# A change to a kernel

A Trainium2 kernel in Tile for eight cores. Each change is traced through the code before it is run; then its result is given, and at the end why.

## The inputs

From the reference program:

~~~python
D_MODEL = 1024
BATCH = 1
SEQ = 2048
DEPTH = 1
CHUNK = 64
Q_BLOCK = 128
MEM_LEN = 256
EPS = 1e-6
MLA_HEADS = 4
MLA_Q_RANK = 256
MLA_KV_RANK = 128
MLA_NOPE = 64
MLA_ROPE = 32
MLA_V = 128
ROPE_THETA = 10000.0
FOX_HEADS = 4
FOX_DIM = 64
CHK_HEADS = 4
CHK_DIM = 64
CHK_LEFT = 8
BAND = (CHK_LEFT + 1) * CHUNK
REL_MAX = 128
REL_SIZE = (CHUNK - 1) + REL_MAX + 1
A_WIDTH = MLA_HEADS * MLA_V
B_WIDTH = FOX_HEADS * FOX_DIM
C_WIDTH = CHK_HEADS * CHK_DIM
MIX_WIDTH = A_WIDTH + B_WIDTH + C_WIDTH
IN_SIZES = (MLA_Q_RANK, MLA_KV_RANK, MLA_ROPE,
            B_WIDTH, B_WIDTH, B_WIDTH, FOX_HEADS,
            C_WIDTH, C_WIDTH, C_WIDTH)
IN_WIDTH = sum(IN_SIZES)
IN_SPLIT_POINTS = tuple(int(v) for v in np.cumsum(IN_SIZES)[:-1])
CROSS_HEADS = 4
CROSS_DIM = 128
CROSS_WIDTH = CROSS_HEADS * CROSS_DIM
FFN_HIDDEN = ((-(-(8 * D_MODEL) // 3) + 255) // 256) * 256
kernel_name = 'hybrid_mla_fox_chunkrel_block'
_drawn_inputs = setup_float32
def setup_float32(seed: int = 0) -> dict:
    key = jax.random.key(0)
    ks = jax.random.split(key, 24)
    def nrm(k, shape, fan_in):
        return jax.random.normal(k, shape, jnp.float32) * (fan_in ** -0.5)
    def gain(k, shape):
        return 1.0 + 0.05 * jax.random.normal(k, shape, jnp.float32)
    L = DEPTH
    return {
        'x': jax.random.normal(ks[0], (BATCH, SEQ, D_MODEL), jnp.float32),
        'mem': jax.random.normal(ks[1], (BATCH, MEM_LEN, D_MODEL), jnp.float32),
        'norm_mix': gain(ks[2], (L, D_MODEL)),
        'w_in': nrm(ks[3], (L, D_MODEL, IN_WIDTH), D_MODEL),
        'q_norm': gain(ks[4], (L, MLA_Q_RANK)),
        'w_uq': nrm(ks[5], (L, MLA_Q_RANK, MLA_HEADS * (MLA_NOPE + MLA_ROPE)), MLA_Q_RANK),
        'kv_norm': gain(ks[6], (L, MLA_KV_RANK)),
        'w_ukv': nrm(ks[7], (L, MLA_KV_RANK, MLA_HEADS * (MLA_NOPE + MLA_V)), MLA_KV_RANK),
        'f_bias': jax.random.uniform(ks[8], (L, FOX_HEADS), jnp.float32, minval=1.0, maxval=4.0),
        'rel_bias': 0.3 * jax.random.normal(ks[9], (L, CHK_HEADS, REL_SIZE), jnp.float32),
        'out_norm': gain(ks[10], (L, MIX_WIDTH)),
        'w_o': nrm(ks[11], (L, MIX_WIDTH, D_MODEL), MIX_WIDTH),
        'norm_cross': gain(ks[12], (L, D_MODEL)),
        'norm_mem': gain(ks[13], (L, D_MODEL)),
        'w_cq': nrm(ks[14], (L, D_MODEL, CROSS_WIDTH), D_MODEL),
        'w_ckv': nrm(ks[15], (L, D_MODEL, 2 * CROSS_WIDTH), D_MODEL),
        'w_co': nrm(ks[16], (L, CROSS_WIDTH, D_MODEL), CROSS_WIDTH),
        'norm_ffn': gain(ks[17], (L, D_MODEL)),
        'w_gu': nrm(ks[18], (L, D_MODEL, 2 * FFN_HIDDEN), D_MODEL),
        'w_down': nrm(ks[19], (L, FFN_HIDDEN, D_MODEL), FFN_HIDDEN),
        'final_norm': gain(ks[20], (D_MODEL,)),
    }
def setup_float32(seed=0):
    import zlib
    import numpy as np
    out = dict(_drawn_inputs(seed))
    spreads = {}
    factors = {'norm_cross': 8.0, 'norm_mem': 8.0, 'norm_ffn': 8.0}
    for name, (base, spread) in spreads.items():
        noise = np.random.default_rng([zlib.crc32(name.encode()), seed]).standard_normal(out[name].shape)
        drawn = base * np.exp(spread * noise) if base else spread * noise
        out[name] = jnp.asarray(drawn.astype(out[name].dtype))
    for name, factor in factors.items():
        out[name] = (out[name] * factor).astype(out[name].dtype)
    return out
def setup_inputs():
    return {k: jnp.asarray(v).astype(jnp.bfloat16) for k, v in setup_float32(0).items()}
~~~

## The kernel

This version passes the check below. Parts that the changes do not touch are left out, as marked.

~~~python
from contextlib import ExitStack
import ml_dtypes
import numpy as np
import concourse.bass as bass
from concourse import mybir
from concourse.replica_groups import get_cc_xor_peer_info
F16, BF, F32 = mybir.dt.float16, mybir.dt.bfloat16, mybir.dt.float32
ACT = mybir.ActivationFunctionType
OP = mybir.AluOpType
AX = mybir.AxisListType.X
GROUPS = [list(range(8))]
EPS = 1e-6
NEG = -1.0e30
S = 2048
D = 1024
FQ, FK, FV, FL, CQ, CK, CV = 416, 672, 928, 1184, 1188, 1444, 1700
HID = 2816
NF = HID // 128
G_CROSS, G_FFN, G_OUT, G_N = 0, 8, 16, 24
def input_shard_spec():
    eight = ("core_a", "core_b", "hbm")
    return {"x": (None, eight, None), "w_ckv": (None, None, eight)}
def _constants():
# ... lines 24 to 29 left out
    def pack(diag):
        m = np.stack([np.stack([diag, allbad]), np.stack([none, diag])])
        return np.where(m, NEG, 0.0).transpose(0, 2, 1, 3)
    kf = 127 - np.arange(128)[:, None]
    strips = []
# ... lines 35 to 51 left out
    tri = (k <= q).astype(np.float32)
    return masks, np.ascontiguousarray(rope), np.ascontiguousarray(cst), tri
def kernel(tc, ins, outs):
    nc = tc.nc
# ... lines 56 to 67 left out
    ext_d = nc.dram_tensor("ext_scratch", [1024], BF)
# ... lines 69 to 73 left out
    def pa(name):
        return psum.tile([128, 1024], F32, name=name, tag="a", bufs=2)
    def pbank(name, tag):
        return psum.tile([128, 512], F32, name=name, tag=tag, bufs=2)
    def pb(name):
        turn[0] += 1
        return pbank(name, "bc"[turn[0] % 2])
    def pt(name):
        turn[0] += 1
        return psum.tile([128, 8, 128], F16, name=name, tag="bc"[turn[0] % 2], bufs=2)
    mm = nc.tensor.matmul
    act = nc.scalar.activation
    dve, pool = nc.vector, nc.gpsimd
    wz = per.tile([128, 512], F16, name="wz")
    dve.memset(wz[:], 0.0)
    wps = psum.tile([128, 512], F32, name="wps", tag="b", bufs=2)
    def busy(n, tile_):
        for _ in range(n):
            mm(tile_, wz[:, 0:128], wz[:], start=True, stop=True)
    busy(13, wps[:])
    x_t = per.tile([128, 2, D], BF, name="x_t")
    xr = ins["x"][0].rearrange("(b p) d -> p b d", p=128)
    nc.sync.dma_start(out=x_t[:, 0, :], in_=xr[:, 0, :])
    cst = per.tile([128, 256], F16, name="cst")
# ... lines 98 to 100 left out
    gmr = per.tile([19, 128], BF, name="gmr")
    for nm, o in (("norm_mix", 0), ("q_norm", 8), ("kv_norm", 10), ("norm_mem", 11)):
        n = ins[nm].shape[1] // 128
        nc.sync.dma_start(out=gmr[o : o + n, :], in_=ins[nm][0].rearrange("(k p) -> k p", p=128))
    stat = es.enter_context(tc.sbuf_pool(name="stat", bufs=2, side="left"))
    early = ExitStack()
    ep = early.enter_context(tc.sbuf_pool(name="early", bufs=1, side="left"))
    w_in = ep.tile([128, 8, 1956], BF, name="w_in")
    win_r = ins["w_in"][0].rearrange("(k p) n -> p k n", p=128)
    for k in range(5):
        nc.sync.dma_start(out=w_in[:, k, :], in_=win_r[:, k, :])
# ... lines 112 to 114 left out
    rope = per.tile([128, 256], F32, name="rope")
    fb = per.tile([128, 4], BF, name="fb")
    ext = per.tile([1, 1024], BF, name="ext")
    sel = per.tile([128, 4], F32, name="sel")
    mem_t = ep.tile([128, 2, D], BF, name="mem_t")
    nc.sync.dma_start(out=ext[:, 192:384], in_=ins["rel_bias"][0, bass.ds(head, 1), :])
    nc.sync.dma_start(out=w_in[:, 5, :], in_=win_r[:, 5, :])
    nc.sync.dma_start(out=mem_t[:], in_=ins["mem"][0].rearrange("(b p) d -> p b d", p=128))
    for k in range(6, 8):
        nc.sync.dma_start(out=w_in[:, k, :], in_=win_r[:, k, :])
    nc.sync.dma_start(out=fb[:], in_=ins["f_bias"][0:1, :].broadcast_to([128, 4]))
    nc.sync.dma_start(out=rope[64:128], in_=rope_d[:, bass.ds(pid * 256, 256)])
    pool.tensor_scalar(ext[:, 192:384], ext[:, 192:384], 8.0, None, OP.mult)
    pool.tensor_copy(ext[:, 0:192], ext[:, 192:193].to_broadcast([1, 192]))
    pool.tensor_copy(ext[:, 384:1024], ext[:, 383:384].to_broadcast([1, 640]))
    nc.sync.dma_start(out=ext_d[:].unsqueeze(0), in_=ext[:])
    grow = per.tile([G_N, 128], BF, name="grow")
    dve.memset(grow[:], 0.0)
    w_uq = ep.tile([128, 2, 4, 128], BF, name="w_uq")
    for k in range(2):
        nc.sync.dma_start(out=w_uq[:, k, :, 0:96], in_=ins["w_uq"][0, k * 128 : k * 128 + 128].rearrange("p (h n) -> p h n", h=4))
    w_ukv = ep.tile([128, 4, 192], BF, name="w_ukv")
    nc.sync.dma_start(out=w_ukv[:], in_=ins["w_ukv"][0].rearrange("p (h n) -> p h n", h=4))
    masks = per.tile([128, 1280], BF, name="masks")
    nc.sync.dma_start(out=masks[:], in_=masks_d[bass.ds(par, 1), :, :].rearrange("o k n -> (o k) n"))
    m_mla = masks[:, 0:256].rearrange("k (j q) -> k j q", j=2)
    m_fox = masks[:, 256:512].rearrange("k (j q) -> k j q", j=2)
    w_ckv = ep.tile([128, 8, 128], BF, name="w_ckv")
    nc.sync.dma_start(out=w_ckv[:], in_=ins["w_ckv"][0].rearrange("(k p) n -> p k n", p=128))
    nc.sync.dma_start(out=sel[:], in_=sel_d[bass.ds(pid, 1), :, :].rearrange("o k n -> (o k) n"))
    strip = per.tile([128, 6, 128], BF, name="strip")
# ... lines 146 to 148 left out
    tri = per.tile([128, 128], F32, name="tri")
    nc.sync.dma_start(out=tri[:], in_=tri_d[:, :])
    for nm, o in (("norm_cross", G_CROSS), ("norm_ffn", G_FFN)):
        n = ins[nm].shape[1] // 128
        nc.sync.dma_start(out=grow[o : o + n, :], in_=ins[nm][0].rearrange("(k p) -> k p", p=128))
    nc.sync.dma_start(out=grow[G_OUT : G_OUT + 4, :], in_=ins["out_norm"][0, 0:512].rearrange("(k p) -> k p", p=128))
    nc.sync.dma_start(out=grow[G_OUT + 4 : G_OUT + 8, 0:64], in_=ins["out_norm"][0, 512:768].rearrange("(k p) -> k p", p=64))
    nc.sync.dma_start(out=grow[G_OUT + 4 : G_OUT + 8, 64:128], in_=ins["out_norm"][0, 768:1024].rearrange("(k p) -> k p", p=64))
    eps = per.tile([128, 1], F32, name="eps")
    dve.memset(eps[:], EPS)
    one = per.tile([128, 1], F32, name="one")
    dve.memset(one[:], 1.0)
    mhalf = per.tile([128, 2], F32, name="mhalf")
    dve.memset(mhalf[:], -0.5)
    identb = per.tile([128, 128], BF, name="identb")
    dve.tensor_copy(identb[:], ident)
    ones16 = per.tile([128, 128], F16, name="ones16")
    pool.memset(ones16[:], 1.0)
    ones32 = per.tile([128, 128], F32, name="ones32")
    pool.memset(ones32[:], 1.0)
    o256 = per.tile([128, 128], BF, name="o256")
    pool.memset(o256[:], 1.0 / 256)
    o128 = per.tile([128, 128], BF, name="o128")
    pool.memset(o128[:], 1.0 / 128)
    o512 = per.tile([128, 128], BF, name="o512")
    pool.memset(o512[:], 1.0 / 512)
    obd = per.tile([128, 128], BF, name="obd")
    pool.memset(obd[:], 0.0)
    pool.memset(obd[0:64, 0:64], 1.0 / 256)
    pool.memset(obd[64:128, 64:128], 1.0 / 256)
    g = per.tile([128, G_N], F32, name="g")
    def rstd_of(ss):
        act(ss[:], ss[:], ACT.Ln, bias=eps[:], scale=1.0 / D)
        act(ss[:], ss[:], ACT.Exp, scale=-0.5)
    def rms_block(src, dst, junk, on_act=True):
        ss = stat.tile([128, 1], F32, name="ss", bufs=4)
        if on_act:
            act(junk, src, ACT.Square, accum_out=ss[:])
        else:
            dve.scalar_tensor_tensor(junk, src, 1.0, src, OP.mult, OP.mult, accum_out=ss[:])
        rstd_of(ss)
        dve.tensor_scalar(dst, src, ss[:], None, OP.mult)
    def transpose_block(src, dst, gain, b, tag=None, on_dve=((0, 5),)):
        tp = psum.tile([128, 8, 128], F16, name="tp%s" % (tag or ""), tag=tag, bufs=2) if tag else pt("tp")
        for k in range(8):
            nc.tensor.transpose(tp[:, k, :], src[:, k * 128 : (k + 1) * 128], ident)
        for lo, hi in on_dve:
            dve.tensor_tensor(
                dst[:, lo:hi, b * 128 : (b + 1) * 128],
                tp[:, lo:hi, :],
                gain[:, lo:hi].unsqueeze(2).to_broadcast([128, hi - lo, 128]),
                OP.mult,
            )
        for k in range(on_dve[-1][1], 8):
            nc.scalar.mul(dst[:, k, b * 128 : (b + 1) * 128], tp[:, k, :], gain[:, k : k + 1])
    wp_es = ExitStack()
    wp = wp_es.enter_context(tc.sbuf_pool(name="wp", bufs=1, side="right"))
    w_o = wp.tile([128, 8, D], BF, name="w_o")
    at_es = ExitStack()
    at = at_es.enter_context(tc.sbuf_pool(name="attn", bufs=1, side="right"))
    rc = at.tile([128, 8, 384], F16, name="rc")
    rf = at.tile([128, 8, 384], F16, name="rf")
    rv = [at.tile([128, 8, 130], F16, name="rv%d" % b) for b in range(2)]
    rm = at.tile([128, 8, 384], F16, name="rm")
    rmv = [at.tile([128, 8, 130], F16, name="rmv%d" % b) for b in range(2)]
    for t in (rc, rf):
        pool.memset(t[64:128], 8.0)
        pool.memset(t[64:128, :, 0:128], 0.0)
    pool.memset(rf[64:68, :, 0:128], 8.0)
    vf = at.tile([128, 16, 66], F16, name="vf")
    vc = at.tile([128, 16, 66], F16, name="vc")
    for t in (vf, vc):
        pool.memset(t[:, :, 64:66], 1.0)
    for t in rmv:
        pool.memset(t[:, :, 128:130], 1.0)
    sy = at.tile([128, 2, 8, 128], F16, name="sy")
    ry = at.tile([128, 2, 8, 128], F16, name="ry")
    kvr = per.tile([128, 8, 256], F16, name="kvr")
    junk = ep.tile([128, D], BF, name="junk")
    junk2 = ep.tile([128, D], BF, name="junk2")
    hn = ep.tile([128, 2, D], F16, name="hn", tag="hn")
    rms_block(x_t[:, 0, :], hn[:, 0, :], junk[:])
    rms_block(x_t[:, 1, :], hn[:, 1, :], junk2[:], on_act=False)
    gps = psum.tile([128, 64], BF, name="gps", tag="c", bufs=2)
    nc.tensor.transpose(gps[:, 0:19], gmr[:], identb[0:19, 0:19])
    gm = per.tile([128, 19], F32, name="gm")
    dve.tensor_copy(gm[:], gps[:, 0:19])
    hT = ep.tile([128, 8, 256], F16, name="hT")
# ... lines 237 to 244 left out
    mn = ep.tile([128, 2, D], F16, name="mn", tag="hn")
    mT = ep.tile([128, 8, 256], F16, name="mT")
    for b in range(2):
        rms_block(mem_t[:, b, :], mn[:, b, :], (junk, junk2)[b][:], on_act=(b == 0))
    wkr = ep.tile([128, 8, 64], BF, name="wkr")
    for k in range(8):
# ... lines 251 to 260 left out
        for t in order:
# ... lines 262 to 268 left out
            )
    pool.tensor_copy(w_uq[:, :, :, 96:112], w_uq[:, :, :, 80:96])
    pool.tensor_copy(w_uq[:, :, :, 112:128], w_uq[:, :, :, 64:80])
    ukn = ep.tile([128, 4, 64], BF, name="ukn")
    pool.tensor_copy(ukn[:], w_ukv[:, :, 0:64])
    pool.tensor_tensor(
        strip[:], strip[:], masks[:, 512:1280].rearrange("k (u q) -> k u q", u=6), OP.add
    )
    lsq = ep.tile([128, 3, 256], BF, name="lsq")
    act(lsq[:, 0:2], lat[:].rearrange("p (t n) -> p t n", t=2), ACT.Square)
    act(lsq[:, 2], lkf[:, 0:256], ACT.Square)
    z = ep.tile([128, 2, 4], F32, name="z")
    dve.tensor_tensor(
        z[:], lkf[:, 256:264].rearrange("t (b h) -> t b h", b=2), fb[:].unsqueeze(1).to_broadcast([128, 2, 4]), OP.add
    )
    sc = [ep.tile([64, 8, n], F16, name="sc%d" % n) for n in (128, 256)]
    sf = [ep.tile([64, 8, n], F16, name="sf%d" % n) for n in (128, 256)]
    sv = [ep.tile([128, 8, 130], F16, name="sv%d" % b) for b in range(2)]
    def evac_v(b, v):
        cp = (nc.scalar.copy, dve.tensor_copy)[b]
        for br in range(2):
            src = v[:, br * 256 : br * 256 + 256].rearrange("t (h d) -> t h d", h=4)
            cp(
                sv[b][:, :, br * 64 : br * 64 + 64].rearrange("t (h p) d -> t h p d", p=2),
                src.unsqueeze(2).to_broadcast([128, 4, 2, 64]),
            )
    def proj_v(b, v, ks=range(8)):
        for k in ks:
            lh = hT[:, k, b * 128 : (b + 1) * 128]
            mm(v[:, 0:256], lh, w_in[:, k, FV : FV + 256], start=(k == 0), stop=(k == 7), skip_group_check=True)
            mm(v[:, 256:512], lh, w_in[:, k, CV : CV + 256], start=False, stop=(k == 7), skip_group_check=True)
    def evac_qk(br, dst, cps_):
        for hp in range(2):
            for zz in range(2):
                h = 2 * hp + zz
                src = qk[br][zz * 64 : zz * 64 + 64, hp * 256 : hp * 256 + 256]
                cps_[0](dst[0][:, 2 * h : 2 * h + 2, :], src.rearrange("d (p t) -> d p t", p=2))
                src = qk[br][zz * 64 : zz * 64 + 64, 512 + hp * 256 : 512 + hp * 256 + 256]
                cps_[1](dst[1][:, 2 * h : 2 * h + 2, :], src.unsqueeze(1).to_broadcast([64, 2, 256]))
    kt = ep.tile([128, 2, 256], F32, name="kt")
    v0 = pbank("v0", "c")
# ... lines 310 to 317 left out
    lr = ep.tile([128, 512], F32, name="lr")
    act(lr[:], lss[:], ACT.Ln, bias=eps[:])
    act(lr[:], lr[:], ACT.Exp, scale=-0.5)
    za = ep.tile([128, 2, 4], F32, name="za")
# ... lines 322 to 326 left out
    zhi = ep.tile([128, 2, 4], F16, name="zhi")
    dve.tensor_copy(zhi[:], z[:])
    dve.tensor_tensor(z[:], z[:], zhi[:], OP.subtract)
    cn = ep.tile([128, 3, 256], F16, name="cn")
# ... lines 331 to 333 left out
            lr[:, (t // 2) * 256 : (t // 2) * 256 + 256], OP.mult, OP.mult,
        )
    evac_qk(1, sc, (dve.tensor_copy, dve.tensor_copy))
    evac_qk(0, sf, (nc.scalar.copy, nc.scalar.copy))
    v1 = pbank("v1", "c")
    proj_v(1, v1)
    for b in range(2):
        cp = (nc.scalar.copy, dve.tensor_copy)[b]
        for w, src in ((0, zhi), (1, z)):
            cp(sv[b][:, :, 128 + w : 129 + w].rearrange("t (h p) o -> t h p o", p=2), src[:, b, :].unsqueeze(2).unsqueeze(3).to_broadcast([128, 4, 2, 1]))
    evac_v(0, v0)
    evac_v(1, v1)
    A2A = "R P S F -> S P R F"
    def all_to_all(rounds):
        pairs = [p for r in rounds for p in r]
        with tc.collective(replica_groups=GROUPS, shared_outs=[d for d, _ in pairs], sems=len(pairs)) as cc:
            sems = iter(cc.sems)
            flying = []
            for r in rounds + [[]]:
                sent = []
                for d, s_ in r:
                    sem = next(sems)
                    sent.append((sem, cc.remote_dma_broadcast_einops(d, s_, remote_sem=sem, rearrange=A2A), d))
                for sem, inc_, d in flying:
                    cc.wait_inc(sem, inc_, acquire=[d])
                flying = sent
    all_to_all([
        [(rc[0:64, :, 0:128], sc[0][:]), (rc[0:64, :, 128:384], sc[1][:])],
        [(rf[0:64, :, 0:128], sf[0][:]), (rf[0:64, :, 128:384], sf[1][:])],
        [(rv[0][:], sv[0][:])],
        [(rv[1][:], sv[1][:])],
    ])
    sm = ep.tile([128, 8, 384], F16, name="sm")
    smv = [ep.tile([128, 8, 128], F16, name="smv%d" % b) for b in range(2)]
# ... lines 368 to 370 left out
    for h in range(4):
        for k in range(2):
            mm(uq[:, h * 256 : h * 256 + 256], w_uq[:, k, h, :], cn[:, k, :], start=(k == 0), stop=(k == 1))
    nc.scalar.copy(sm[0:64, :, 0:128], uq[0:64, :].rearrange("d (s t) -> d s t", s=8))
    dve.tensor_tensor(
        sm[64:128, :, 0:128].rearrange("d (h p) t -> d h p t", p=2), uq[64:128, :].rearrange("d (h p t) -> d h p t", h=4, p=2),
        rope[64:128].rearrange("d (p t) -> d p t", p=2).unsqueeze(1).to_broadcast([64, 4, 2, 128]), OP.mult,
    )
    busy(5, wm[:])
    pp = at_es.enter_context(tc.sbuf_pool(name="pp", bufs=3, side="right"))
    DEN_LO, DEN_HI = 2.0 ** -7, 2.0 ** 15
# ... lines 382 to 384 left out
    def p_tile(redo):
        return pp.tile([128, 2, 512], F16, name="p", tag="p", bufs=3)
    def shift_rows(src, mx, o=96):
        m8 = at.tile([128, 8], F32, name="m8")
        dve.tensor_reduce(m8[:], mx[:], AX, OP.max, negate=True)
        l16 = at.tile([128, 8], F16, name="l16")
        dve.tensor_scalar(l16[:], m8[:], 0.125, None, OP.mult)
        t = pa("mrow")
        for i in range(8):
            mm(t[o : o + 1, i * 128 : i * 128 + 128], l16[:, i : i + 1], ident, start=True, stop=True)
        dve.tensor_copy(src[o : o + 1], t[o : o + 1, :].rearrange("o (i t) -> o i t", i=8))
    def row_max(qv, kv, name, first, bias):
        mx = at.tile([128, 8, 2], F32, name=name)
        dve.memset(mx[:], NEG)
        for i in range(8):
            for s_, r0 in enumerate(range(first(i), i + 1, 4)):
# ... lines 401 to 409 left out
                dve.tensor_reduce(mx[:, i, s_ : s_ + 1], t[:, 0 : n * 256], AX, OP.max)
        return mx
    def causal_main(qv, kv, mask, scale, values_of, redo=False, shift=None):
        steps = []
        for hf in range(2):
            na = 4 * hf + 4
            hold = {}
            for a in range(na):
# ... lines 418 to 420 left out
                def scores(a=a, i0=i0, n=n, hf=hf, hold=hold):
                    t = pa("st").rearrange("k (j q) -> k j q", j=2)
                    for jj in range(2):
                        mm(t[:, jj, 0 : n * 128], kv[:, a, jj * 128 : jj * 128 + 128], qv[:, i0 : i0 + n, :], start=True, stop=True)
                        if shift:
                            mm(t[:, jj, 0 : n * 128], shift[0][:], shift[1][:, i0 : i0 + n, :], start=False, stop=True, skip_group_check=True)
                        if a >= 4 * hf:
                            mm(t[:, jj, 0:128], ident, mask[:, jj, :], start=False, stop=True, skip_group_check=True)
                    p = p_tile(redo)
                    act(p[:, :, 0 : n * 128], t[:, :, 0 : n * 128], ACT.Exp, scale=scale)
                    hold[a] = p
                def values(a=a, i0=i0, hf=hf, hold=hold):
                    values_of(hf, a, i0, hold.pop(a), hold)
                steps.append((scores, values))
        return steps
    def finish(o, n, w, i, part, lo, dens, tag):
        rec = stat.tile([128, 4, 1], F32, name="rec", bufs=2)
        yq = pp.tile([128, 4 * 64], F16, name="yq", tag="yq", bufs=2)[:].rearrange("q (j d) -> q j d", j=n)
        dve.reciprocal(rec[:, 0:n], o[:, :, w : w + 1])
        dve.tensor_tensor(yq, o[:, :, 0:w], rec[:, 0:n].to_broadcast([128, n, w]), OP.mult)
        if dens is not None:
            dve.tensor_copy(dens[:, i : i + n], o[:, :, w])
        t = psum.tile([128, 4, 128], F16, name="yt", tag=tag, bufs=2)
        for j in range(n):
            nc.tensor.transpose(t[lo : lo + w, j, :], yq[:, j, :], ident)
        dve.tensor_copy(sy[lo : lo + w, part, i : i + n, :], t[lo : lo + w, 0:n, :])
    def causal_values(v, w, part, dens, tags):
        per = 4 // len(tags)
        def go(hf, a, i0, p, hold):
            if a == 0:
                hold["acc"] = [pbank("acc", t)[:].rearrange("q (j c) -> q j c", j=per) for t in tags]
            for i in range(i0, 4 * hf + 4):
                o = hold["acc"][(i - 4 * hf) // per]
                for jj in range(2):
                    mm(
                        o[:, i % per, 0 : w + 1], p[:, jj, (i - i0) * 128 : (i - i0 + 1) * 128], v(a, jj),
                        start=(a == 0 and jj == 0 and i % per == 0), stop=(a == i and jj == 1), skip_group_check=True,
                    )
            if a >= 4 * hf and a % per == per - 1:
                g_ = (a - 4 * hf) // per
                finish(hold["acc"][g_], per, w, a - per + 1, part, 0, dens, tags[g_])
        return go
    strip_v = strip[:].rearrange("k (t w) q -> k w t q", w=2)
    def chunk_main(dens, redo=False):
        cacc = {}
        def step(a):
            n = min(3, 8 - a)
            hold = {}
            def scores():
                t = pa("st").rearrange("k (j q) -> k j q", j=2)
                for jj in range(2):
                    mm(t[:, jj, 0 : n * 128], ckv[:, a, jj * 128 : jj * 128 + 128], cqv[:, a : a + n, :], start=True, stop=False)
                    mm(t[:, jj, 0 : n * 128], flip, strip_v[:, 1 - jj, 0:n, :], start=False, stop=True)
                p = p_tile(redo)
                act(p[:, :, 0 : n * 128], t[:, :, 0 : n * 128], ACT.Exp, scale=0.125)
                hold["p"] = p
            def values():
                for bk in range(2):
                    if a == (0, 2)[bk]:
                        cacc[bk] = pbank("acc", "b")[:].rearrange("q (j c) -> q j c", j=4)
                p = hold["p"]
                for i in range(a, a + n):
                    for jj in range(2):
                        mm(
                            cacc[i // 4][:, i % 4, 0:65], p[:, jj, (i - a) * 128 : (i - a + 1) * 128], vc[:, 2 * a + jj, 0:65],
                            start=(jj == 0 and (a, i) in ((0, 0), (2, 4))), stop=(jj == 1 and a == i), skip_group_check=True,
                        )
                if a in (3, 7):
                    finish(cacc[a // 4], 4, 64, a - 3, 0, 64, dens, "b")
            return scores, values
        return [step(a) for a in range(8)]
    def out_of_range(dens):
        ok = at.tile([128, 24], F16, name="ok")
        dve.tensor_scalar(ok[:], dens[:], DEN_LO, None, OP.is_ge)
        dve.scalar_tensor_tensor(ok[:], dens[:], DEN_HI, ok[:], OP.is_le, OP.mult)
        t = pbank("okc", "c")
        mm(t[0:1, 0:24], ones16[:, 0:1], ok[:], start=True, stop=True)
        n = at.tile([1, 1], F32, name="okn")
        dve.tensor_reduce(n[:], t[0:1, 0:24], AX, OP.min)
        bad = at.tile([1, 1], mybir.dt.int32, name="bad")
        dve.tensor_scalar(bad[:], n[:], 127.5, None, OP.is_lt)
        return nc.values_load(bad[0:1, 0:1], min_val=0, max_val=1)
    lf = at.tile([128, 16], F32, name="lf")
    for b in range(2):
        dve.tensor_tensor(lf[:, b::2], rv[b][:, :, 128], rv[b][:, :, 129], OP.add)
    inc = at.tile([128, 16], F32, name="inc")
    pre = at.tile([128, 16], F32, name="pre")
    dve.memset(pre[:], 0.0)
    dve.tensor_tensor_scan(inc[:], ones32[:, 0:16], lf[:], 0.0, OP.mult, OP.add)
    dve.tensor_copy(pre[:, 1:16], inc[:, 0:15])
    cps = pbank("cps", "c")
    mm(cps[:, 0:16], tri[:], lf[:], start=True, stop=False)
    mm(cps[:, 0:16], ones32[:], pre[:], start=False, stop=True)
    kq = at.tile([128, 48], F16, name="kq")
    cum = at.tile([128, 16], F32, name="cum")
    cq = at.tile([128, 8], F32, name="cq")
    hi32 = at.tile([128, 16], F32, name="hi32")
# ... lines 518 to 520 left out
    dve.tensor_scalar(ko[:, 0], kv_, -1.0, None, OP.mult)
    dve.tensor_tensor(hv_, kv_, ko[:, 0], OP.add)
    dve.tensor_scalar(ko[:, 1], hv_, -1.0, None, OP.mult)
    dve.tensor_scalar(cq[:], cum[:, 0::2], sel[:, 2:3], None, OP.mult)
    dve.scalar_tensor_tensor(cq[:], cum[:, 1::2], sel[:, 3:4], cq[:], OP.mult, OP.add)
    dve.tensor_copy(kq[:, 32:40], cq[:])
    dve.tensor_tensor(kq[:, 40:48], cq[:], kq[:, 32:40], OP.subtract)
    kqp = psum.tile([128, 128], F16, name="kqp", tag="c", bufs=2)
    nc.tensor.transpose(kqp[0:48, :], kq[:], ident)
    kqT = at.tile([48, 128], F16, name="kqT")
    dve.tensor_copy(kqT[:], kqp[0:48, :])
    for j in range(2):
        nc.sync.dma_start(out=rf[65:67, :, 128 + j * 128 : 256 + j * 128], in_=kqT[j * 16 : j * 16 + 16, :])
    nc.sync.dma_start(out=rf[64:68:3, :, 0:128], in_=kqT[32:48, :])
    for b in range(2):
        pool.tensor_copy(vc[:, b::2, 0:64], rv[b][:, :, 64:128])
    for b in range(2):
        pool.tensor_copy(vf[:, b::2, 0:64], rv[b][:, :, 0:64])
    dens = at.tile([128, 24], F32, name="dens")
    def fox_values(d):
        return causal_values(lambda a, jj: vf[:, 2 * a + jj, 0:65], 64, 0, d, "b")
    def mla_values(d):
        return causal_values(lambda a, jj: rmv[jj][:, a, 0:129], 128, 1, d, "bc")
    MSC = 96.0 ** -0.5
    steps = chunk_main(dens[:, 0:8])
    steps += causal_main(fqv, fkv, m_fox, 0.125, fox_values(dens[:, 8:16]))
    steps += causal_main(mqv, mkv_, m_mla, MSC, mla_values(dens[:, 16:24]))
    def run(todo):
        todo[0][0]()
        for j in range(len(todo)):
            if j + 1 < len(todo):
                todo[j + 1][0]()
            todo[j][1]()
            yield
    def run_all(todo):
        for _ in run(todo):
            pass
    def diag_bias(mask):
        return lambda i, c: (mask[:, c - 2 * i, :], ident) if c >= 2 * i else (None, None)
    todo = run(steps)
    for _ in range(5):
        next(todo)
    for gp in range(2):
        kn = pbank("kn", "c")
        mm(kn[:, 0:256], ukn[:, 2 * gp : 2 * gp + 2, :].rearrange("p h n -> p (h n)"), cn[:, 2, :], start=True, stop=True)
        for zz in range(2):
            h = 2 * gp + zz
            dve.tensor_copy(
                sm[0:64, 2 * h : 2 * h + 2, 128:384],
                kn[zz * 64 : zz * 64 + 64, 0:256].unsqueeze(1).to_broadcast([64, 2, 256]),
            )
    pool.tensor_tensor(kt[64:96, 0, :], kt[64:96, 0, :], kt[64:96, 1, :], OP.add)
    for r in (64, 96):
        pool.tensor_copy(sm[r : r + 32, :, 128:384], kt[64:96, 0, :].unsqueeze(1).to_broadcast([32, 8, 256]))
    for b in range(2):
        mv = pbank("mv", "c")
        mm(mv[:], cn[:, 2, b * 128 : b * 128 + 128], w_ukv[:, :, 64:192], start=True, stop=True)
        src = mv[:].rearrange("t (h d) -> t h d", h=4)
        dve.tensor_copy(
            smv[b][:].rearrange("t (h p) d -> t h p d", p=2), src.unsqueeze(2).to_broadcast([128, 4, 2, 128])
        )
    all_to_all([[(rm[:], sm[:]), (rmv[0][:, :, 0:128], smv[0][:]), (rmv[1][:, :, 0:128], smv[1][:])]])
    for _ in range(3):
        next(todo)
    gps2 = psum.tile([128, 64], BF, name="gps2", tag="c", bufs=2)
    nc.tensor.transpose(gps2[:, 0:G_N], grow[:], identb[0:G_N, 0:G_N])
    dve.tensor_copy(g[:], gps2[:, 0:G_N])
    for b in range(2):
        transpose_block(mn[:, b, :], mT, gm[:, 11:19], b, tag="c", on_dve=((0, 8),))
    mkv = pbank("mkv", "c")
    for k in range(8):
        mm(mkv[:, 0:256], w_ckv[:, k, :], mT[:, k, :], start=(k == 0), stop=(k == 7))
    for b in range(2):
        for k in range(8):
            mm(mkv[:, 256 + b * 128 : 384 + b * 128], mT[:, k, b * 128 : b * 128 + 128], w_ckv[:, k, :], start=(k == 0), stop=(k == 7))
    mk1 = ep.tile([128, 256], F32, name="mk1")
    smk = ep.tile([128, 256], F16, name="smk")
    dve.tensor_scalar(mk1[:], mkv[:, 0:256], sel[:, 0:1], None, OP.mult)
    dve.scalar_tensor_tensor(smk[:], mkv[:, 256:512], sel[:, 1:2], mk1[:], OP.mult, OP.add)
    with tc.collective(replica_groups=GROUPS, shared_outs=[kvr[:]], sems=1) as cc:
        i0 = cc.remote_dma_broadcast_einops(kvr[:], smk[:], remote_sem=cc.sems[0], repeat="R p f -> S p R f")
        cc.wait_inc(cc.sems[0], i0, acquire=[kvr[:]])
    early.close()
    la = es.enter_context(tc.sbuf_pool(name="late", bufs=1, side="left"))
    x1 = la.tile([128, 2, D], F32, name="x1")
    w_dn = la.tile([128, NF, D], BF, name="w_dn")
    w_cq = la.tile([128, 8, 512], BF, name="w_cq")
    yn = la.tile([128, 8, 256], F16, name="yn")
    fT = la.tile([128, 8, 256], F16, name="fT")
    w_co = la.tile([128, 4, D], BF, name="w_co")
    gu_es = ExitStack()
    gu = gu_es.enter_context(tc.sbuf_pool(name="gu", bufs=4, side="left"))
    wdn_r = ins["w_down"][0].rearrange("(f p) n -> p f n", p=128)
    wgu_r = ins["w_gu"][0].rearrange("(k p) (s n) -> p k s n", p=128, s=2)
    def load_gu(c):
        wg = gu.tile([128, 8, 2, 256], BF, name="wg")
        for s_ in range(2):
            nc.sync.dma_start(out=wg[:, :, s_, :], in_=wgu_r[:, :, s_, c * 256 : c * 256 + 256])
        return wg
    nc.sync.dma_start(out=w_cq[:], in_=ins["w_cq"][0].rearrange("(k p) n -> p k n", p=128))
    nc.sync.dma_start(out=w_co[:], in_=ins["w_co"][0].rearrange("(k p) n -> p k n", p=128))
    pool.tensor_copy(w_o[0:1, :, 0:1], rmv[0][0:1, 0, 0:8].unsqueeze(2))
    nc.sync.dma_start(out=w_o[:, 0:4, :], in_=ins["w_o"][0, 0:512].rearrange("(k p) n -> p k n", p=128))
    nc.sync.dma_start(out=w_o[0:64, 4:8, :], in_=ins["w_o"][0, 512:768].rearrange("(k p) n -> p k n", p=64))
    nc.sync.dma_start(out=w_o[64:128, 4:8, :], in_=ins["w_o"][0, 768:1024].rearrange("(k p) n -> p k n", p=64))
    wgs = [load_gu(c) for c in range(4)]
    for _ in todo:
        pass
    with tc.high_priority():
        redo = out_of_range(dens)
    with tc.If(redo > 0, preferred_fallthrough_block=False):
        shift_rows(cqv, row_max(cqv, ckv, "mx", lambda i: max(0, i - 2), lambda i, c: (strip[:, 2 * i + 1 - c, :], flip)))
        run_all(chunk_main(None, redo=True))
        shift_rows(fqv, row_max(fqv, fkv, "mx", lambda i: 0, diag_bias(m_fox)))
        run_all(causal_main(fqv, fkv, m_fox, 0.125, fox_values(None), redo=True))
        eight = at.tile([1, 128], F16, name="eight")
        dve.memset(eight[:], 8.0)
        msh = at.tile([1, 8, 128], F16, name="msh")
        shift_rows(msh, row_max(mqv, mkv_, "mx", lambda i: 0, diag_bias(m_mla)), 0)
        run_all(causal_main(mqv, mkv_, m_mla, MSC, mla_values(None), redo=True, shift=(eight, msh)))
    all_to_all([[(ry[:, part], sy[:, part]) for part in range(2)]])
    for lo in range(0, NF, 4):
        hi = min(lo + 4, NF)
        pool.tensor_copy(w_dn[0:1, lo:hi, 0:1], ry[0:1, 1, 0, 0 : hi - lo].unsqueeze(2))
        nc.sync.dma_start(out=w_dn[:, lo:hi, :], in_=wdn_r[:, lo:hi, :])
    yg = sy
    ysq = [pp.tile([128, 8, 128], BF, name="ysq%d" % part, tag="p", bufs=3) for part in range(2)]
    yr = at.tile([128, 2, 2, 128], F32, name="yr")
    yss = pbank("yss", "c")
    for b in range(2):
        for part in range(2):
            src, sq = ry[:, part, b::2, :], ysq[part][:, b::2, :]
            if part == 0:
                act(sq, src, ACT.Square)
            else:
                dve.tensor_tensor(sq, src, src, OP.mult)
        for part in range(2):
            o = b * 256 + part * 128
# ... lines 659 to 667 left out
    for b in range(2):
        for part in range(2):
            kk = 0 if part else 4
            dve.tensor_tensor(
                yn[:, kk : kk + 4, b * 128 : b * 128 + 128], yg[:, part, b::2, :],
                yr[:, b, part].unsqueeze(1).to_broadcast([128, 4, 128]), OP.mult,
            )
    at_es.close()
    cr_es = ExitStack()
    cr = cr_es.enter_context(tc.sbuf_pool(name="cross", bufs=1, side="right"))
    cj = [cr.tile([128, D], BF, name="cj%d" % b) for b in range(2)]
    hc = [cr.tile([128, D], F16, name="hc%d" % b) for b in range(2)]
    hcT = cr.tile([128, 8, 256], F16, name="hcT")
    qc = [cr.tile([128, 4, 128], F16, name="qc%d" % b) for b in range(2)]
    pc = [cr.tile([128, 4, 256], F16, name="pc%d" % b) for b in range(2)]
    pT = [cr.tile([128, 8, 128], F16, name="pT%d" % b) for b in range(2)]
    oT = [cr.tile([128, 4, 128], F16, name="oT%d" % b) for b in range(2)]
    def halves():
        return [pbank("half%d" % n, "bc"[n]) for n in range(2)]
    def add_norm(b, t, resid):
        ss = stat.tile([128, 3], F32, name="ss3", bufs=4)
        for n in range(2):
            c = slice(n * 512, n * 512 + 512)
            dve.tensor_tensor(x1[:, b, c], t[n][:], resid[:, b, c], OP.add)
            act(cj[b][:, c], x1[:, b, c], ACT.Square, accum_out=ss[:, n : n + 1])
        dve.tensor_scalar(ss[:, 2:3], ss[:, 0:1], 1.0 / D, EPS, OP.mult, OP.add)
        act(ss[:, 1:2], ss[:, 1:2], ACT.Ln, bias=ss[:, 2:3], scale=1.0 / D)
        act(ss[:, 1:2], ss[:, 1:2], ACT.Exp, scale=-0.5)
        dve.tensor_scalar(hc[b][:, 0:512], x1[:, b, 0:512], ss[:, 1:2], None, OP.mult)
        nc.scalar.mul(hc[b][:, 512:1024], x1[:, b, 512:1024], ss[:, 1:2])
    def stage_o(b):
        xo = halves()
        for n in range(2):
            for kk in (4, 5, 6, 7, 0, 1, 2, 3):
                mm(
                    xo[n][:], yn[:, kk, b * 128 : b * 128 + 128], w_o[:, kk, n * 512 : n * 512 + 512],
                    start=(kk == 4), stop=(kk == 3),
                )
        add_norm(b, xo, x_t)
    def stage_q(b):
        transpose_block(hc[b], hcT, g[:, G_CROSS : G_CROSS + 8], b, tag="a", on_dve=(((0, 4), (4, 8)), ((0, 5),))[b])
        t = pa("qcp")
        for k in range(8):
            for h in range(4):
                mm(
                    t[:, h * 128 : h * 128 + 128], w_cq[:, k, h * 128 : h * 128 + 128], hcT[:, k, b * 128 : b * 128 + 128],
                    start=(k == 0 and h == 0), stop=(k == 7), skip_group_check=True,
                )
        dve.tensor_scalar(qc[b][:], t[:, 0:512].rearrange("p (h t) -> p h t", h=4), 128.0 ** -0.5, None, OP.mult)
    def stage_s(b):
# ... lines 718 to 720 left out
        mxx = stat.tile([128, 4], F32, name="mxx")
        sums = stat.tile([128, 4], F32, name="sums")
# ... lines 723 to 730 left out
    def stage_v(b):
# ... lines 732 to 734 left out
        for hp in range(2):
            tp = psum.tile([128, 4, 128], F16, name="ctp", tag="a", bufs=2)
# ... lines 737 to 744 left out
    def stage_c(b):
        t = halves()
        for n in range(2):
            for h in range(4):
                mm(t[n][:], oT[b][:, h, :], w_co[:, h, n * 512 : n * 512 + 512], start=(h == 0), stop=(h == 3))
        add_norm(b, t, x1)
    def stage_f(b):
        transpose_block(hc[b], fT, g[:, G_FFN : G_FFN + 8], b, tag="a", on_dve=(((0, 4), (4, 8)), ((0, 5),))[b])
# ... lines 753 to 761 left out
    aT = ff.tile([128, NF, 256], BF, name="aT")
    fin = ff.tile([128, D], BF, name="fin")
    pool.dma_start(out=fin[:], in_=ins["final_norm"][:].unsqueeze(0).broadcast_to([128, D]))
    sl = cr_es.enter_context(tc.sbuf_pool(name="sil", bufs=3, side="right"))
    def gate_up(t, f, lo, hi, first):
        wg = wgs[f // 2]
        for s_ in range(2):
            for k in range(8):
                mm(
                    t[:, s_ * 256 + lo : s_ * 256 + hi], wg[:, k, s_, (f % 2) * 128 : (f % 2) * 128 + 128], fT[:, k, lo:hi],
                    start=(first and s_ == 0 and k == 0), stop=(k == 7), skip_group_check=True,
                )
    def silu_mul(t, f):
        si = sl.tile([128, 256], F32, name="si")
        act(si[:], t[:, 0:256], ACT.Silu)
        dve.tensor_tensor(aT[:, f, :], si[:], t[:, 256:512], OP.mult)
# ... lines 778 to 795 left out
    ro = [tl.tile([128, 8, D], BF, name="ro%d" % b) for b in range(2)]
    ov = out[0].rearrange("(r b p) d -> b p r d", r=8, b=2)
    rr = tl.tile([128, 8], F32, name="rr")
# ... lines 799 to 801 left out
    with tc.collective(replica_groups=GROUPS, shared_outs=[ro[0][:], ro[1][:], rr[:]], sems=4) as cc:
        def to_rank0(sends, waits, entry=False):
            for arm in tc.SwitchCoreId([mybir.EngineType.Pool], n=256):
                rank = arm.logical % 8
                to = {r: get_cc_xor_peer_info(arm.logical - rank + r, r, node_id_4=arm.node_id_4) for r in range(1, 8)}
                if rank == 0 and entry:
                    cc.wait_entry_barrier(synchronizes=[])
                for sem, place, src in sends if rank else ():
                    cc.remote_dma(
                        place(rank), src, remote_sem=sem,
                        pid=to[rank].peer_pid, routing_id=to[rank].peer_routing_id, dma_engine_mask=to[rank].peer_dma_mask,
                    )
                for sem, place in waits if rank == 0 else ():
                    cc.wait_inc(sem, sum(bin(t.peer_dma_mask).count("1") for t in to.values()), acquire=[place])
        for b in range(2):
            cols = ((0, 512), (512, 1024)) if b == 0 else ((0, 512), (512, 768), (768, 1024))
            ss = stat.tile([128, 6], F32, name="fss", bufs=1)
            so = tl.tile([128, D], BF, name="so%d" % b)
            fj = tl.tile([128, D], BF, name="fj%d" % b)
            for n, (lo, hi) in enumerate(cols):
# ... lines 822 to 824 left out
                xh = x1[:, b, lo:hi]
                dve.scalar_tensor_tensor(xh, t[:, 0 : hi - lo], 1.0, xh, OP.mult, OP.add, accum_out=ss[:, 3:4])
                act(fj[:, lo:hi], xh, ACT.Square, accum_out=ss[:, n : n + 1])
                if n == 0:
# ... lines 829 to 831 left out
                if b == 1 and n == 0:
                    un = tl.tile([128, 512], BF, name="un")
                    dve.tensor_tensor(un[:], xh, fin[:, 0:512], OP.mult)
                    to_rank0([(cc.sems[1], lambda r: ro[1][:, r, 0:512], un[:])], [])
            rst = tl.tile([128, 1], F32, name="rst%d" % b)
# ... lines 837 to 849 left out
            scaled = [tl.tile([128, n, 512], BF, name="scaled%d" % n) for n in (4, 3)]
# ... lines 851 to 862 left out
~~~

## The check

Each version is built for the chip and then run in the instruction-level simulator with its race detector on. The run must end, and the outputs must be finite and agree with the reference within bounds. A version can fail by a data race, a semaphore race, a deadlock, NaN or inf, wrong values, a read of memory that it has not written, or a refusal by the build. The simulator fills memory that was never written with NaN and refuses most reads of bytes that still belong to an earlier tile. Tile gives a tile its slot at its first write; tiles of one tag take their slots in the order in which the code first writes them, while other ready work may be reordered; a deadlock over slots is found when the kernel is built.

## Change 1, to the kernel above

~~~diff
--- before.py
+++ after.py
@@ -208,17 +208,13 @@
     at = at_es.enter_context(tc.sbuf_pool(name="attn", bufs=1, side="right"))
     rc = at.tile([128, 8, 384], F16, name="rc")
     rf = at.tile([128, 8, 384], F16, name="rf")
-    rv = [at.tile([128, 8, 130], F16, name="rv%d" % b) for b in range(2)]
+    rv = [at.tile([128, 8, 134], F16, name="rv%d" % b) for b in range(2)]
     rm = at.tile([128, 8, 384], F16, name="rm")
     rmv = [at.tile([128, 8, 130], F16, name="rmv%d" % b) for b in range(2)]
     for t in (rc, rf):
         pool.memset(t[64:128], 8.0)
         pool.memset(t[64:128, :, 0:128], 0.0)
     pool.memset(rf[64:68, :, 0:128], 8.0)
-    vf = at.tile([128, 16, 66], F16, name="vf")
-    vc = at.tile([128, 16, 66], F16, name="vc")
-    for t in (vf, vc):
-        pool.memset(t[:, :, 64:66], 1.0)
     for t in rmv:
         pool.memset(t[:, :, 128:130], 1.0)
     sy = at.tile([128, 2, 8, 128], F16, name="sy")
@@ -283,13 +279,16 @@
     )
     sc = [ep.tile([64, 8, n], F16, name="sc%d" % n) for n in (128, 256)]
     sf = [ep.tile([64, 8, n], F16, name="sf%d" % n) for n in (128, 256)]
-    sv = [ep.tile([128, 8, 130], F16, name="sv%d" % b) for b in range(2)]
+    sv = [ep.tile([128, 8, 134], F16, name="sv%d" % b) for b in range(2)]
+    for t in sv:
+        pool.memset(t[:, :, 64:66], 1.0)
+        pool.memset(t[:, :, 130:132], 1.0)
     def evac_v(b, v):
         cp = (nc.scalar.copy, dve.tensor_copy)[b]
         for br in range(2):
             src = v[:, br * 256 : br * 256 + 256].rearrange("t (h d) -> t h d", h=4)
             cp(
-                sv[b][:, :, br * 64 : br * 64 + 64].rearrange("t (h p) d -> t h p d", p=2),
+                sv[b][:, :, br * 66 : br * 66 + 64].rearrange("t (h p) d -> t h p d", p=2),
                 src.unsqueeze(2).to_broadcast([128, 4, 2, 64]),
             )
     def proj_v(b, v, ks=range(8)):
@@ -340,7 +339,7 @@
     for b in range(2):
         cp = (nc.scalar.copy, dve.tensor_copy)[b]
         for w, src in ((0, zhi), (1, z)):
-            cp(sv[b][:, :, 128 + w : 129 + w].rearrange("t (h p) o -> t h p o", p=2), src[:, b, :].unsqueeze(2).unsqueeze(3).to_broadcast([128, 4, 2, 1]))
+            cp(sv[b][:, :, 132 + w : 133 + w].rearrange("t (h p) o -> t h p o", p=2), src[:, b, :].unsqueeze(2).unsqueeze(3).to_broadcast([128, 4, 2, 1]))
     evac_v(0, v0)
     evac_v(1, v1)
     A2A = "R P S F -> S P R F"
@@ -482,7 +481,7 @@
                 for i in range(a, a + n):
                     for jj in range(2):
                         mm(
-                            cacc[i // 4][:, i % 4, 0:65], p[:, jj, (i - a) * 128 : (i - a + 1) * 128], vc[:, 2 * a + jj, 0:65],
+                            cacc[i // 4][:, i % 4, 0:65], p[:, jj, (i - a) * 128 : (i - a + 1) * 128], rv[jj][:, a, 66:131],
                             start=(jj == 0 and (a, i) in ((0, 0), (2, 4))), stop=(jj == 1 and a == i), skip_group_check=True,
                         )
                 if a in (3, 7):
@@ -502,7 +501,7 @@
         return nc.values_load(bad[0:1, 0:1], min_val=0, max_val=1)
     lf = at.tile([128, 16], F32, name="lf")
     for b in range(2):
-        dve.tensor_tensor(lf[:, b::2], rv[b][:, :, 128], rv[b][:, :, 129], OP.add)
+        dve.tensor_tensor(lf[:, b::2], rv[b][:, :, 132], rv[b][:, :, 133], OP.add)
     inc = at.tile([128, 16], F32, name="inc")
     pre = at.tile([128, 16], F32, name="pre")
     dve.memset(pre[:], 0.0)
@@ -532,13 +531,9 @@
     for j in range(2):
         nc.sync.dma_start(out=rf[65:67, :, 128 + j * 128 : 256 + j * 128], in_=kqT[j * 16 : j * 16 + 16, :])
     nc.sync.dma_start(out=rf[64:68:3, :, 0:128], in_=kqT[32:48, :])
-    for b in range(2):
-        pool.tensor_copy(vc[:, b::2, 0:64], rv[b][:, :, 64:128])
-    for b in range(2):
-        pool.tensor_copy(vf[:, b::2, 0:64], rv[b][:, :, 0:64])
     dens = at.tile([128, 24], F32, name="dens")
     def fox_values(d):
-        return causal_values(lambda a, jj: vf[:, 2 * a + jj, 0:65], 64, 0, d, "b")
+        return causal_values(lambda a, jj: rv[jj][:, a, 0:65], 64, 0, d, "b")
     def mla_values(d):
         return causal_values(lambda a, jj: rmv[jj][:, a, 0:129], 128, 1, d, "bc")
     MSC = 96.0 ** -0.5
@@ -558,7 +553,11 @@
     def diag_bias(mask):
         return lambda i, c: (mask[:, c - 2 * i, :], ident) if c >= 2 * i else (None, None)
     todo = run(steps)
-    for _ in range(5):
+    pool.tensor_copy(w_o[0:1, :, 0:1], rmv[0][0:1, 0, 0:8].unsqueeze(2))
+    nc.sync.dma_start(out=w_o[:, 0:4, :], in_=ins["w_o"][0, 0:512].rearrange("(k p) n -> p k n", p=128))
+    nc.sync.dma_start(out=w_o[0:64, 4:8, :], in_=ins["w_o"][0, 512:768].rearrange("(k p) n -> p k n", p=64))
+    nc.sync.dma_start(out=w_o[64:128, 4:8, :], in_=ins["w_o"][0, 768:1024].rearrange("(k p) n -> p k n", p=64))
+    for _ in range(7):
         next(todo)
     for gp in range(2):
         kn = pbank("kn", "c")
@@ -576,23 +575,27 @@
         mv = pbank("mv", "c")
         mm(mv[:], cn[:, 2, b * 128 : b * 128 + 128], w_ukv[:, :, 64:192], start=True, stop=True)
         src = mv[:].rearrange("t (h d) -> t h d", h=4)
-        dve.tensor_copy(
+        nc.scalar.copy(
             smv[b][:].rearrange("t (h p) d -> t h p d", p=2), src.unsqueeze(2).to_broadcast([128, 4, 2, 128])
         )
     all_to_all([[(rm[:], sm[:]), (rmv[0][:, :, 0:128], smv[0][:]), (rmv[1][:, :, 0:128], smv[1][:])]])
-    for _ in range(3):
-        next(todo)
+    next(todo)
     gps2 = psum.tile([128, 64], BF, name="gps2", tag="c", bufs=2)
     nc.tensor.transpose(gps2[:, 0:G_N], grow[:], identb[0:G_N, 0:G_N])
     dve.tensor_copy(g[:], gps2[:, 0:G_N])
+    next(todo)
     for b in range(2):
         transpose_block(mn[:, b, :], mT, gm[:, 11:19], b, tag="c", on_dve=((0, 8),))
+        next(todo)
     mkv = pbank("mkv", "c")
     for k in range(8):
         mm(mkv[:, 0:256], w_ckv[:, k, :], mT[:, k, :], start=(k == 0), stop=(k == 7))
+        if k % 4 == 3:
+            next(todo)
     for b in range(2):
         for k in range(8):
             mm(mkv[:, 256 + b * 128 : 384 + b * 128], mT[:, k, b * 128 : b * 128 + 128], w_ckv[:, k, :], start=(k == 0), stop=(k == 7))
+        next(todo)
     mk1 = ep.tile([128, 256], F32, name="mk1")
     smk = ep.tile([128, 256], F16, name="smk")
     dve.tensor_scalar(mk1[:], mkv[:, 0:256], sel[:, 0:1], None, OP.mult)
@@ -619,10 +622,6 @@
         return wg
     nc.sync.dma_start(out=w_cq[:], in_=ins["w_cq"][0].rearrange("(k p) n -> p k n", p=128))
     nc.sync.dma_start(out=w_co[:], in_=ins["w_co"][0].rearrange("(k p) n -> p k n", p=128))
-    pool.tensor_copy(w_o[0:1, :, 0:1], rmv[0][0:1, 0, 0:8].unsqueeze(2))
-    nc.sync.dma_start(out=w_o[:, 0:4, :], in_=ins["w_o"][0, 0:512].rearrange("(k p) n -> p k n", p=128))
-    nc.sync.dma_start(out=w_o[0:64, 4:8, :], in_=ins["w_o"][0, 512:768].rearrange("(k p) n -> p k n", p=64))
-    nc.sync.dma_start(out=w_o[64:128, 4:8, :], in_=ins["w_o"][0, 768:1024].rearrange("(k p) n -> p k n", p=64))
     wgs = [load_gu(c) for c in range(4)]
     for _ in todo:
         pass
~~~

### Trace

1. The hunks, in order.
   - `rv[b]` grows from 130 to 134 columns; `vf`, `vc` and their memsets go.
   - `sv[b]` grows to 134 columns. Pool memsets of columns 64:66 and 130:132 are added. `evac_v` writes at `br * 66`.
   - The two log-gate columns move from 128, 129 to 132, 133.
   - The chunk matmul's moving operand becomes `rv[jj][:, a, 66:131]`.
   - `lf` reads columns 132 and 133.
   - The Pool copies into `vc` and `vf` go, and `fox_values` reads `rv[jj][:, a, 0:65]`.
   - The Pool copy `w_o[0:1, :, 0:1]` from `rmv[0]` and the three `w_o` DMAs move to just after `todo = run(steps)`; 7 steps are then drawn instead of 5.
   - The `smv` evacuation moves to `nc.scalar.copy`.
   - Steps are drawn among the tag-"c" work on `gps2`, `tp` and `mkv`.
   - The old site of the `w_o` loads is removed.

2. Column layout of `sv`. `br=0` fills 0:64 and `br=1` fills 66:130. The memsets fill 64:66 and 130:132; the gates fill 132 for `w=0` and 133 for `w=1`. That is 64+2+64+2+2 = 134, with every column written once and no overlap. The memsets stand before the evacuations and touch disjoint columns. All columns are therefore written before `(rv[0][:], sv[0][:])` is sent, and source and destination are both [128, 8, 134].

3. Do the new matmul operands carry the same values? Formerly `vc[:, b::2, 0:64]` took `rv[b][:, :, 64:128]`, so `vc[:, 2*a+jj]` was block `a` of `rv[jj]`. Now a=0, jj=0 reads `rv[0][:, 0, 66:131]`: 64 values, then column 130, a one. a=3, jj=1 reads `rv[1][:, 3, 66:131]`, and a=7, jj=1 reads `rv[1][:, 7, 66:131]`. Fox reads 0:65, whose last column, 64, is a one. Each width is 65, matching `0:65` on the output. The ones arrive with the remote data, and the collective's `acquire=[d]` covers the whole `rv`. The operands are F16 in SBUF, starting at even byte offsets, so they are legal. `lf` still adds the high and low gate halves.

4. Removed buffers and space. `vf` and `vc` were 2 x 16 x 66 x 2 = 4224 bytes per partition. `rv` grows by 2 x 8 x 4 x 2 = 128 bytes, and so does `sv`. Growth is small and the right side shrinks. No printed line still names `vf` or `vc`. The redo branch reads `rv` before `at_es.close()`, so its lifetime suffices.

5. Moved `w_o` loads. The line that now stands before the step draws is `pool.tensor_copy(w_o[0:1, :, 0:1], rmv[0][0:1, 0, 0:8].unsqueeze(2))`. It reads partition 0, rank index 0, columns 0 to 7 of `rmv[0]`. Who has written those 16 bytes?
   - The setup memset is `pool.memset(t[:, :, 128:130], 1.0)`: columns 128 and 129 only.
   - The remaining printed writer is `all_to_all([[(rm[:], sm[:]), (rmv[0][:, :, 0:128], smv[0][:]), ...]])`, which covers columns 0:128.

   That collective is issued after the seven draws, the `kn` work and the `mv` work. In code order the read now precedes it. In the old place, after `early.close()`, the read followed the `wait_inc(... acquire=[d])` on `rmv[0]`.

6. Could reordering put the read after the collective? Tile keeps dependencies in traced order: the copy is traced first, so the later remote write into `rmv[0]` is a write after this read and must wait for it. The collective cannot supply the data. The first memset gives `rmv[0]` its slot but leaves columns 0:8 unwritten. The attention pool sits on the right side above `wp`, and no printed earlier pool there has left data behind. The bytes are thus never-written fill, NaN in the simulator, on every core and every schedule.

7. Does the later load hide it? The first DMA, `out=w_o[:, 0:4, :]`, and the one for `w_o[0:64, 4:8, :]` overwrite the copied elements at partition 0, column 0, for all eight k. The NaN would not reach the output through `w_o`. The read itself is still of unwritten bytes, and the check lists such a read as a failure on its own account. The DMAs wait for the copy by write-after-write, so nothing precludes the copy from executing.

8. Drawn steps. The draws are 7, then 1, 1, 2 in the transposes, 2 in the mkv loop (k=3, k=7) and 2 in the b loop, for 15 of the 32 steps. Steps 0 to 7 are chunk, 8 to 19 fox. The 15 draws run values 0 to 14 and scores up to 15. MLA starts at step 20, so no score reads `rm` and no MLA accumulator takes tag "c" in this stretch.

9. Slots with two buffers. The fox accumulator and its `yt` use tag "b"; chunk's second `cacc` and `yt` also use "b", in unchanged order. `gps2`, two `tp` and `mkv` stay on "c", interleaved with steps on "a" and "b" only. The `mkv` bank is distinct from those banks, so a step's `start=True` cannot clear its bits; the PSUM page of the Trainium skill confines that clear to the output's own bank. No cycle of slots appears.

10. `nc.scalar.copy` on `mv`. The ScalarE page lists a plain copy, and the PSUM page lets ScalarE read PSUM. It writes `smv[b]` as F16 in SBUF, and the broadcast stands on the source. The shapes are [128, 4, 2, 128] on both sides. Legal.

11. Weighing. The `rv` repacking and the step interleaving hold by steps 2 to 4 and 8 to 10. The moved Pool copy is a gate that now precedes the writer of what it reads. It is certain on every schedule and is met early in the attention phase, before any output. The forecast is a read of never-written memory. The remaining doubt is whether the check objects to a read whose copied value is wholly overwritten, or reports the NaN as such.

Verdict before the run: it reads memory that it has not written, or goes out of bounds (chance of passing: 8 in 100).

### Result

The version read memory that it had not written, or went out of bounds.

~~~text
concourse.bass_interp.WorkerFailure: Worker process crashed during simulation: 1 (exit code 1), 2 (exit code 1), 3 (exit code 1), 4 (exit code 1), 5 (exit code 1), 6 (exit code 1), 7 (exit code 1), 8 (exit code 1)
Worker 1 raised RuntimeError: Attempt to read data for sbuf tensor rmv0_213 (id: 40) accessed memory that's uninitialized
(The other workers' errors are in this exception's `raised`, and on stderr.)
~~~

## Trying a fix

Step 5 of the trace found this fault: the tensor `rmv0_213` in the message is `rmv[0]`, read by the moved `pool.tensor_copy` before its collective fills columns 0 to 7. The moved gate needs a source already received at its new place, and `rv[0]` from the first exchange is one.

~~~diff
--- before.py
+++ after.py
@@ -554,5 +554,5 @@
         return lambda i, c: (mask[:, c - 2 * i, :], ident) if c >= 2 * i else (None, None)
     todo = run(steps)
-    pool.tensor_copy(w_o[0:1, :, 0:1], rmv[0][0:1, 0, 0:8].unsqueeze(2))
+    pool.tensor_copy(w_o[0:1, :, 0:1], rv[0][0:1, 0, 0:8].unsqueeze(2))
     nc.sync.dma_start(out=w_o[:, 0:4, :], in_=ins["w_o"][0, 0:512].rearrange("(k p) n -> p k n", p=128))
     nc.sync.dma_start(out=w_o[0:64, 4:8, :], in_=ins["w_o"][0, 512:768].rearrange("(k p) n -> p k n", p=64))
~~~

The collective over `rv[0]` is traced before the gate and acquires the whole tile, so columns 0 to 7 hold received values. The shape, dtype and size of the read are unchanged, and the `w_o` loads still overwrite all eight copied elements. No space is added. The remaining risk is a second fault hidden behind the early stop, in the repacked `rv` or in the steps drawn among the tag "c" work; the recount of columns and slots found none. Chance of passing: 89 in 100.

The patched version passed the check.

The passing run confirms the patch on the whole changed kernel, though not on a chip, and proves no hunk alone. The patch cures the fault: the gate now waits for received data. It keeps the early place of the `w_o` loads but gives up the wait for the second exchange of the two that overwrite the copied elements, so they may overlap it. Moving the gate and loads after that `all_to_all`, with `rmv[0]` kept as source, is another place to mend.

## Why change 1 failed

Of this core's accesses of the named buffers, a wait declared through `acquire=` holds only those that are traced after it. Before the change the copy stood after `early.close()`, behind the exchange that fills its source, and the declared wait protected it.

On a chip the values would likely do no harm, since two of the loads overwrite all eight copied elements before any matmul uses them. Not run on a chip.

The trace in hindsight. Steps 5 and 6 decided it. The doubt left in step 11, whether a read whose copied value is later overwritten is refused, is settled by the message.

Recounted: 134 columns in `sv`, 4224 bytes for `vf` and `vc`, 128 bytes of growth each for `rv` and `sv`, 15 of 32 steps drawn; all hold.

Step 6's claim about earlier pool data in those bytes leaned on left-out lines, and the message bears out its conclusion. The patched version keeps the `rv` repacking, the drawn steps and the `nc.scalar.copy` evacuation, so steps 2 to 4 and 8 to 10 agree with its pass in the simulator.

To carry over. When a gating copy is moved ahead of a collective, list which columns of its source have been written by then: a memset of other columns gives the tile a slot, not data, and of the accesses to the named buffers `acquire=` orders only those traced after it.
